# Hybrid RWKV and forgetting-attention layer with layer norms and squared-ReLU feed-forward

A Trainium2 kernel in Tile, and a series of changes to it. Each change is traced through the code, then its result is given.

The kernel projects 512 prompt and 128 sample tokens through w_in, runs eight RWKV head pairs and eight fox attention pairs, and then applies w_o, two layer norms and a squared-ReLU feed-forward. The mixing stage is written as Python generators: dense emits the projection units, and rwkv_half, fox and the other chains are resumed between them when the estimated clock in Products and their conditions allow it. TensorE instructions keep the order in which the code emits them, while the waits between engines and DMAs follow from the tracked accesses to each tile. Projections pass through DRAM tiles such as fscr and scr, and finished 128-row blocks pass through yscr. Afterwards first_columns gathers fifteen of the sixteen blocks into the high and low parts of yT, which reuse the slots of xT, and starts the w_o product; fox writes the last block into yT itself.

## The inputs

The reference program's inputs, by name, type and shape:

~~~text
x_prompt: float32 [1, 512, 2048]
x_sample: float32 [8, 16, 2048]
cache_fox_k: float32 [1, 8, 128, 16, 64]
cache_fox_v: float32 [1, 8, 128, 16, 64]
cache_fox_logf: float32 [1, 8, 128, 16]
state_rwkv_wkv: float32 [1, 8, 16, 64, 64]
state_rwkv_shift: float32 [1, 8, 1, 3360]
w_in: float32 [1, 2048, 7472]
rwkv_mu: float32 [1, 3360]
rwkv_w0: float32 [1, 1024]
rwkv_w2: float32 [1, 64, 1024]
rwkv_a0: float32 [1, 1024]
rwkv_a2: float32 [1, 64, 1024]
rwkv_g2: float32 [1, 160, 1024]
rwkv_k_k: float32 [1, 1024]
rwkv_k_a: float32 [1, 1024]
rwkv_r_k: float32 [1, 16, 64]
rwkv_lnx_g: float32 [1, 1024]
rwkv_lnx_b: float32 [1, 1024]
fox_b_f: float32 [1, 16]
fox_out_g: float32 [1, 1024]
w_o: float32 [1, 2048, 2048]
ln1_g: float32 [1, 2048]
ln1_b: float32 [1, 2048]
w_up: float32 [1, 2048, 8192]
w_down: float32 [1, 8192, 2048]
ln2_g: float32 [1, 2048]
ln2_b: float32 [1, 2048]
~~~

## The kernel

This version passes the check below. Parts that the changes do not touch are left out, as marked.

~~~python
import math
from contextlib import ExitStack
import numpy as np
import concourse.bass as bass
import concourse.tile as tile
from concourse import mybir
from concourse.masks import make_identity
from concourse._compat import with_exitstack
F32 = mybir.dt.float32
F32R = mybir.dt.float32r
BF16 = mybir.dt.bfloat16
AF = mybir.ActivationFunctionType
ALU = mybir.AluOpType
PSUM = bass.MemoryType.PSUM
DRAM = bass.MemoryType.DRAM
P = 128
D = 2048
KT = D // P
NP = 512
NS = 128
NT = NP + NS
HF = NT // 2
NTT = NT // P
RW = 1024
RPROJ = 3360
FOX0 = RPROJ
PTOT = 7472
DFF = 8192
NPAIR = 8
DB = 8
DS = 16
T = 64
NCH = NT // T
ALPHA = 2.0 ** 0.25
LN_EPS = 1e-5
GN_EPS = 64e-5
RMS_EPS = 1e-6
ATT_SCALE = 64 ** -0.5
DEC = math.exp(-0.5)
LN_SHIFT = 17
BIG = 1e37
EXT = 513 + 17 * 8
def constants():
# ... lines 44 to 70 left out
    parts["par"] = ((t2 % 32) // DS == t2 // 32) + 0 * p
    at, cols = {}, 0
    for k, v in parts.items():
        at[k] = (cols, v.shape[1])
        cols += v.shape[1]
    return np.ascontiguousarray(np.concatenate([np.asarray(v, np.float32) for v in parts.values()], 1)), at
NEXT = {
    "P0": (7.5, "128x128"),
    "A0": (6.8, "64x128"),
    "A1": (2.2, "128x128"),
    "A2": (9.8, "128x128"),
    "Z": (8.9, "64x128"),
    "bt": (3.2, "128x128"),
    "iq": (39.0, "32x32"),
    "ir": (1.6, "32x32"),
    "c0": (0.5, "64x64"),
    "x": (0.9, "64x64"),
    "u": (0.65, "128x64"),
    "u2": (0.0, "64x64"),
    "s": (0.4, "64x64"),
    "sa": (0.9, "64x64"),
    "ua": (2.4, "128x64"),
    "y": (0.6, "128x128"),
    "yq": (1.1, "128x128"),
    "end": (1.1, "128x128"),
    "sg": (0.0, "128x128"),
    "so": (1.7, "128x64"),
    "l0": (14.5, "16x128"),
    "F0": (2.8, "64x128"),
    "F0v": (0.0, "128x128"),
    "F1": (1.0, "128x128"),
    "p": (1.0, "128x128"),
    "pv": (2.0, "128x128"),
    "kc": (3.8, "128x32"),
    "sp": (1.1, "128x128"),
    "spv": (3.4, "128x128"),
    "o": (15.5, "128x128"),
    "sh": (1.5, "128x128"),
    "gg": (9.2, "128x128"),
    "s1": (2.7, "64x128"),
    "s2": (5.3, "64x128"),
}
SCAN = ("c0", "s", "sa", "x", "u", "ua", "u2")
class Chain:
    def __init__(self, gen, pe):
        self.gen, self.pe, self.at, self.label, self.cond, self.done = gen, pe, 0.0, None, None, False
        self.step()
    def step(self):
        self.pe.log.append((self.pe.count, self.label))
        try:
            got = next(self.gen)
        except StopIteration:
            self.done, self.label = True, "done"
            return
        self.label, self.cond, since = (got + (None,))[:3] if isinstance(got, tuple) else (got, None, None)
        wait, self.tile = NEXT[self.label]
        self.at = (self.pe.clock if since is None else since) + wait
    def ready(self):
        return not self.done and self.pe.clock >= self.at and (self.cond is None or self.cond())
class Products:
    def __init__(self, pe):
        self.pe, self.clock, self.count, self.log = pe, 0.0, 0, []
    def matmul(self, out, lhsT, rhs, start, stop, **more):
        n = rhs.free_size()
        big = lhsT.free_size() > 64 and lhsT.shape[0] > 64
        self.clock += (n + 32) / 2400 if rhs.dtype == F32R else max(4 * n / 2400, 0.19 if big else 0.05)
        self.count += 1
        self.pe.matmul(out, lhsT=lhsT, rhs=rhs, start=start, stop=stop, **more)
    def transpose(self, out, in_, identity):
        self.clock += 0.11
        self.count += 1
        self.pe.transpose(out, in_, identity)
@with_exitstack
def hybrid_layer_kernel(
# ... lines 145 to 147 left out
    ln1_g, ln1_b, w_up, w_down, ln2_g, ln2_b, table,
    y_prompt, y_sample, p_k, p_v, p_logf, p_wkv, p_shift, s_k, s_v, s_logf, s_wkv, s_shift,
):
    nc = tc.nc
    V, A, G, SY = nc.vector, nc.scalar, nc.gpsimd, nc.sync
    PE = Products(nc.tensor)
    ctx.enter_context(tc.manual_schedule(engines={mybir.EngineType.PE}))
    w_in, w_o, w_up, w_down = w_in[0], w_o[0], w_up[0], w_down[0]
    const = ctx.enter_context(tc.tile_pool(name="const", bufs=1))
    act = ctx.enter_context(tc.tile_pool(name="act", bufs=1))
    dram = ctx.enter_context(tc.tile_pool(name="dram", bufs=1, space=DRAM))
    pd = ctx.enter_context(tc.tile_pool(name="pd", bufs=3, space=PSUM))
    pq = ctx.enter_context(tc.tile_pool(name="pq", bufs=5, space=PSUM))
    def bank(name):
        return pq.tile([P, 512], F32, tag="pq", name=name)
    def dbank(name):
        return pd.tile([P, 512], F32, tag="pd", name=name)
# ... lines 165 to 167 left out
    keep = const.tile([P, kept], F32, name="keep")
    SY.dma_start(keep, table[:, :kept])
    mix = ExitStack()
    tabs = mix.enter_context(tc.tile_pool(name="tabs", bufs=1))
    tab = tabs.tile([P, split_at - kept], F32, name="tab")
    SY.dma_start(tab, table[:, kept:split_at])
    tab16 = tabs.tile([P, table.shape[1] - split_at], BF16, name="tab16")
    G.dma_start(tab16, table[:, split_at:])
    def cst(name):
        o, n = at[name]
        if o < kept:
            return keep[:, o:o + n]
        if o < split_at:
            return tab[:, o - kept:o - kept + n]
        return tab16[:, o - split_at:o - split_at + n]
# ... lines 183 to 185 left out
    def bc(ap, n, axis=1):
        shape = list(ap.shape)
        shape.insert(axis, n)
        return ap.unsqueeze(axis).to_broadcast(shape)
    def split(srcs, shape, name, b):
        raw = stg.tile(shape, F32, tag="raw", name=f"raw{name}", bufs=b[0])
        o = 0
        for src in srcs:
            n = src.shape[-1]
            SY.dma_start(raw[:, :, o:o + n], src)
            o += n
        hi = stg.tile(shape, F32R, tag="hi", name=f"hi{name}", bufs=b[1])
        lo = stg.tile(shape, F32R, tag="lo", name=f"lo{name}", bufs=b[2])
        A.activation(hi, raw, AF.Copy)
        V.tensor_tensor(out=lo, in0=raw, in1=hi.bitcast(F32), op=ALU.subtract)
        return hi, lo
    def three(out, lh, ll, rh, rl, start, stop, **more):
        PE.matmul(out, lhsT=lh, rhs=rh, start=start, stop=False, **more)
        PE.matmul(out, lhsT=lh, rhs=rl, start=False, stop=False, **more)
        PE.matmul(out, lhsT=ll, rhs=rh, start=False, stop=stop, **more)
    class Parts:
        def __init__(self, name):
            self.h, self.l = ([act.tile([P, 4, NT], F32R, tag=f"t{c}{g}", name=f"{name}{c}{g}") for g in range(4)]
                              for c in "hl")
        def hi(self, k):
            return self.h[k // 4][:, k % 4, :]
        def lo(self, k):
            return self.l[k // 4][:, k % 4, :]
# ... lines 214 to 226 left out
    xT = Parts("x")
    def transpose_split(src, t, a, name):
        for g in range(4):
            pt = bank(f"{name}{t}_{g}")
            for i in range(4):
                PE.transpose(pt[:, i * P:(i + 1) * P], src[:, (4 * g + i) * P:(4 * g + i + 1) * P], ident)
            p3 = pt.rearrange("p (i t) -> p i t", i=4)
            oh = a.h[g][:, :, t * P:(t + 1) * P]
            ol = a.l[g][:, :, t * P:(t + 1) * P]
            A.activation(oh, p3, AF.Copy)
            V.tensor_tensor(out=ol, in0=p3, in1=oh.bitcast(F32), op=ALU.subtract)
    def xrows(t):
        if t < 4:
            return x_prompt[0, t * P:(t + 1) * P, :]
        return x_sample.rearrange("b t d -> (b t) d")
    with tc.tile_pool(name="xin", bufs=NTT) as xin:
        for t in range(NTT):
            xt = xin.tile([P, D], F32, name="xt")
# ... lines 245 to 248 left out
    yscr = [dram.tile([P, NT], F32, name=f"yscr{k}") for k in range(KT)]
    scr = dram.tile([24, P, EXT], F32, name="scr")
    fscr = dram.tile([4 * NPAIR, P, NT], F32, name="fscr")
    lscr = dram.tile([3, P, NT], F32, name="lscr")
    cneg = dram.tile([16, NT], F32, name="cneg")
    cpos = dram.tile([16, NT], F32, name="cpos")
    ccum = dram.tile([DB, 16, P], F32, name="ccum")
    hscr = [dram.tile([P, D], F32, name=f"hscr{t}") for t in range(NTT)]
    ascr = [dram.tile([P, NT], F32, name=f"ascr{f}") for f in range(DFF // P)]
    par = mix.enter_context(tc.tile_pool(name="par", bufs=1, reuse_waits="tile"))
    wk = mix.enter_context(tc.tile_pool(name="wk", bufs=1, reuse_waits="tile"))
    stg = mix.enter_context(tc.tile_pool(name="stg", bufs=1, reuse_waits="tile"))
    prm = par.tile([P, 91], F32, name="prm")
    stT = par.tile([P, DB, 26], F32, name="stT")
    stE = par.tile([32, DB], F32, name="stE")
    shc = par.tile([P, 9, 26], F32, name="shc")
    she = par.tile([32, 9], F32, name="she")
    bf = par.tile([48, 1], F32, name="bf")
    dv = par.tile([P, 4, 8], F32, name="dv")
    lnb = par.tile([P, 2], F32, name="lnb")
# ... lines 269 to 271 left out
    WB, PB, LB, LOB, SB = 8, 4, 2, (2, 2, 2), (3, 2, 2)
    def half(name, rows=P, cols=HF, tag="w"):
        t = wk.tile([P, 336 if tag == "w" else HF], F32, tag=tag, name=name, bufs=WB if tag == "w" else PB)
        return t[:rows, :cols]
# ... lines 276 to 305 left out
    def pcol(kind, j):
        o = {"mu": 0, "w0": 27, "a0": 35, "k_k": 43, "k_a": 51, "r_k": 59, "g": 67, "b": 75, "og": 83}[kind]
        return prm[:, o + j:o + j + 1]
    def frames(c, n, pa, pb, name):
        e = wk.tile([P, EXT], F32, tag="ev", name=f"ev{name}", bufs=2)[:n]
        es = e[:, 513:].rearrange("p (b t) -> p b t", b=DB)
        G.memset(e[:, 0:1], 0.0)
        G.tensor_copy(es[:, :, 0], stT[:, :, c] if c < 26 else stE)
        A.activation(e[:, 1:HF + 1], pa[:n, :HF], AF.Copy)
        A.activation(e[:, HF + 1:513], pb[:n, 0:192], AF.Copy)
        A.activation(es[:, :, 1:17], pb[:n, 192:HF].rearrange("p (b t) -> p b t", b=DB), AF.Copy)
        last = shc[:, :, c] if c < 26 else she
        G.tensor_copy(last[:, 0:1], e[:, 512:513])
        G.tensor_copy(last[:, 1:9], es[:, :, 16])
        return e
# ... lines 321 to 340 left out
    def lora(i):
        c, name = 24 + i, ("lor", "sg1", "sg2")[i]
        n = P if c < 26 else 32
        def out(pa, pb):
# ... lines 345 to 354 left out
            if i == 2:
                fl.append(wk.tile([P, NT], F32, tag="oo", name="fl")[32:48])
# ... lines 357 to 360 left out
    def forget():
        def fh(name, tag, cols=NT):
            bufs = 2 if tag in ("f", "p") else 1
            return wk.tile([66 if tag[1:2] == "x" else P, cols], F32, tag=tag, name=name, bufs=bufs)[32:48]
# ... lines 365 to 377 left out
        cl = wk.tile([P, 4 * P], F32, tag="cc", name="cl", bufs=2)[:, :P].rearrange("p (b h) -> p b h", b=DB)
# ... lines 379 to 383 left out
        lf = wk.tile([P, 512], F32, tag="p", name="lf", bufs=2)[:, :80].rearrange("p (t h) -> p t h", h=16)
# ... lines 385 to 389 left out
        cc = wk.tile([P, 512], F32, tag="p", name="cct", bufs=2)[:, :P]
# ... lines 391 to 395 left out
        s0 = wk.tile([P, 512], F32, tag="pT", name="fs0")[32:48, :P]
# ... lines 397 to 407 left out
    def rsqrt(x, name, scale=1.0, bias=0.0, tag="w"):
        y = half(f"rq{name}", tag=tag)
        A.activation(y, x, AF.Ln, scale=scale)
        A.activation(y, y, AF.Exp, scale=-0.5, bias=bias)
        t = half(f"rn{name}", tag=tag)
        G.tensor_tensor(out=t, in0=y, in1=y, op=ALU.mult)
        V.tensor_tensor(out=t, in0=t, in1=x, op=ALU.mult)
        G.tensor_scalar(out=t, in0=t, scalar1=-0.5, scalar2=1.5, op0=ALU.mult, op1=ALU.add)
        V.tensor_tensor(out=y, in0=y, in1=t, op=ALU.mult)
        return y
    def c5(t):
        return t.rearrange("p (c t) -> p c t", c=5)
    def rwkv_half(idx):
# ... lines 421 to 423 left out
        if hf == 0:
            lw = wk.tile([P, P], F32, tag="lw", name=f"lw{j}")
# ... lines 426 to 468 left out
        vp = wk.tile([P, HF + 2 * T], F32, tag="vp", name=f"vp{nm}")
# ... lines 470 to 474 left out
        bv = wk.tile([P, HF], F32, tag="bv", name=f"bv{nm}", bufs=LB)
# ... lines 476 to 482 left out
        ec = wk.tile([P, HF], F32, tag="ec", name=f"ec{nm}", bufs=LB)
        A.activation(ec, cc, AF.Exp)
        A.activation(cc, cc, AF.Exp, scale=-1.0)
        ar = wk.tile([P, 5, 2, T], F32, tag="ar", name=f"ar{nm}", bufs=2)
        bk = wk.tile([P, 5, 2, T], F32, tag="bk", name=f"bk{nm}", bufs=2)
# ... lines 488 to 495 left out
        HS = [slice(0, 64), slice(64, 128)]
        LO = [slice(64, 96), slice(0, 32)]
        UP = [slice(96, 128), slice(32, 64)]
        yield "Z", lambda: st["scanned"] >= idx - 1
        z = wk.tile([P, 2, 5, P], F32, tag="z", name=f"z{nm}", bufs=2)
# ... lines 501 to 512 left out
        zd = wk.tile([P, 5, 32], F32, tag="zd", name=f"zd{nm}", bufs=2)
# ... lines 514 to 516 left out
        mt = wk.tile([P, 5, T], F32, tag="mt", name=f"mt{nm}", bufs=2)
        x = mt[:, :, 32:64]
        G.tensor_copy(x, bc(cst("unit"), 5))
        for s in range(31):
            w = 31 - s
            row = wk.tile([P, 5, 32], F32, tag="row", name=f"row{nm}_{s}", bufs=2)
            V.stream_shuffle(out=row[:, :, :w], in_=zd[:, :, s + 1:], mask=[s] * 32)
            tm = wk.tile([P, 5, 32], F32, tag="tm", name=f"tm{nm}_{s}", bufs=2)
# ... lines 525 to 530 left out
        bt = wk.tile([P, 5, P], F32, tag="bt", name=f"bt{nm}")
        uv = wk.tile([P, 5, 2, T], F32, tag="uv", name=f"uv{nm}")
# ... lines 533 to 550 left out
        x0t = wk.tile([P, 5, 32], F32, tag="x0t", name=f"x0t{nm}")
        V.transpose(out=x0t, in_=x)
        q = wk.tile([P, 5, 32], F32, tag="iq", name=f"iq{nm}")
# ... lines 554 to 576 left out
        S = st["S"]
        def fresh(c):
            cb = bank(f"c{nm}{c}")
            for h in range(2):
                PE.matmul(cb[HS[1 - h], 0:T], lhsT=z[HS[h], h, c, 0:T], rhs=uv[HS[h], c, h, :], start=True,
                          stop=hf == 0 and c == 0)
            return cb
        cb = fresh(0)
        for c in range(5):
            sample = c >= npr
            first = hf == 0 and c == 0
            if sample:
                g = c - npr
                am = wk.tile([P, 4, T], F32, tag="am", name=f"am{nm}{c}")
# ... lines 591 to 594 left out
            for h in range(2):
                if sample:
                    for b in range(4):
                        PE.matmul(cb[HS[1 - h], 0:T], lhsT=am[HS[h], b, :], rhs=s0T[HS[h], 4 * g + b, :],
                                  start=False, stop=b == 3)
                elif not first:
                    PE.matmul(cb[HS[1 - h], 0:T], lhsT=ar[HS[h], c, 0, :], rhs=S[HS[h], :], start=False, stop=True)
            xsb = wk.tile([P, T], F32, tag="xsb", name=f"xsb{nm}{c}", bufs=2)
            V.tensor_copy(xsb, cb[:, 0:T])
            yield "x"
            for h in range(2):
                PE.matmul(cb[HS[1 - h], T:2 * T], lhsT=mt[HS[1 - h], c, :], rhs=xsb[HS[1 - h], :], start=True, stop=True)
            for h in range(2):
                A.activation(uv[HS[1 - h], c, h, :], cb[HS[1 - h], T:2 * T], AF.Copy)
            if sample:
                ums = []
                for h in range(2):
                    um = wk.tile([P, 4, T], F32, tag=f"um{h}", name=f"um{nm}{c}{h}")
                    (V, G)[h].tensor_tensor(out=um, in0=bc(uv[:, c, h, :], 4),
                                            in1=cst("bsel").unsqueeze(2).to_broadcast([P, 4, T]), op=ALU.mult)
                    ums.append(um)
            yield "ua" if sample else "u"
            so = cb[:, 2 * T:6 * T]
            if not sample:
                for h in range(2):
                    PE.matmul(so[HS[h], 0:T], lhsT=bt[:, c, 64 * h:64 * h + 64], rhs=uv[:, c, h, :],
                              start=True, stop=True)
                Sn = wk.tile([P, T], F32, tag="S", name=f"S{nm}{c}", bufs=3)
                if first:
                    V.tensor_copy(Sn, so[:, 0:T])
                else:
                    V.scalar_tensor_tensor(out=Sn, in0=S, scalar=wt[:, c, :], in1=so[:, 0:T], op0=ALU.mult, op1=ALU.add)
            if sample:
                for h in range(2):
                    PE.matmul(so[HS[h], :], lhsT=bt[:, c, 64 * h:64 * h + 64],
                              rhs=ums[h].rearrange("p b v -> p (b v)"), start=True, stop=True)
            for h in range(2):
                PE.matmul(yb[HS[h], T * c:T * c + T], lhsT=uv[:, c, h, :], rhs=z[:, h, c, T:], start=True, stop=first)
            yield "u2"
            for h in range(2):
                if sample:
                    for b in range(4):
                        PE.matmul(yb[HS[h], T * c + DS * b:T * c + DS * b + DS], lhsT=s0T[HS[h], 4 * g + b, :],
                                  rhs=ar[HS[h], c, 1, DS * b:DS * b + DS], start=False, stop=b == 3)
                elif not first:
                    PE.matmul(yb[HS[h], T * c:T * c + T], lhsT=S[HS[h], :], rhs=ar[HS[h], c, 1, :],
                              start=False, stop=True)
            nb = fresh(c + 1) if c < 4 else None
            if sample:
                sg = s0T[:, 4 * g:4 * g + 4, :]
                V.tensor_tensor(out=sg, in0=so.rearrange("p (b v) -> p b v", b=4), in1=sg, op=ALU.add)
                we = c5(ec)[:, c, :].rearrange("p (b t) -> p b t", b=4)[:, :, DS - 1:DS]
                G.tensor_tensor(out=sg, in0=sg, in1=we.to_broadcast([P, 4, T]), op=ALU.mult)
            else:
                S = Sn
            cb = nb
        st["S"] = S
        st["scanned"] = idx + 1
        ys = half(f"ys{nm}", tag="wp")
        A.activation(ys, yb[:, :HF], AF.Copy)
        yield "y", lambda: st["posted"] >= idx
        lg = wk.tile([P, 2 * P], F32, tag="lg", name=f"lg{nm}")
        SY.dma_start(lg[:, 0:P], g2[0, 0:P, cs])
        SY.dma_start(lg[0:32, P:], g2[0, P:160, cs])
        yc = bank(f"yc{nm}")
        PE.matmul(yc[:, :HF], lhsT=bcent, rhs=ys, start=True, stop=True)
        sq = half(f"yq{nm}", tag="wp")
        A.activation(sq, yc[:, :HF], AF.Square)
        yield "yq"
        pt = bank(f"yv{nm}")
        PE.matmul(pt[:, :HF], lhsT=bmean, rhs=sq, start=True, stop=True)
# ... lines 666 to 674 left out
        SY.dma_start(gt, lscr[2, 0:32, o:o + HF])
        yield "gg"
        pt = bank(f"gg{nm}")
        PE.matmul(pt[:, :HF], lhsT=lg[:, 0:P], rhs=gs, start=True, stop=False)
# ... lines 679 to 684 left out
    def states(j):
        s0T = wk.tile([P, DB, T], F32, tag="s0T", name=f"s0T{j}")
        pt = None
        for g in range(2):
            s0 = wk.tile([64, 4, 2, T], F32, tag="s0", name=f"s0{j}{g}")
# ... lines 690 to 700 left out
    def finals(j, S, s0T):
# ... lines 702 to 704 left out
        so = wk.tile([P, 4, T], F32, tag="am", name=f"so{j}")[0:64, 0:2]
        A.activation(so, pt[0:64, 0:P].rearrange("p (h k) -> p h k", h=2), AF.Copy)
        SY.dma_start(p_wkv[0, 0, 2 * j:2 * j + 2].rearrange("h v k -> v h k"), so)
        for g in range(2):
# ... lines 709 to 711 left out
            sf = wk.tile([64, 4, 2, T], F32, tag="s0", name=f"sf{j}{g}")
# ... lines 713 to 716 left out
    def rkv(i, j):
        c = 8 * i + j
        name = f"{'rkv'[i]}{j}"
        def out(pa, pb):
            SY.dma_start(scr[c], frames(c, P, pa, pb, name))
        yield from features(w_in, [(c * P, P)], xT, name, 4, out, LOB)
    def full(name, rows=P):
        t = wk.tile([P, NT], F32, tag="f", name=name, bufs=2)
        return t[:rows, :]
    def foxin(i, j):
        c0 = FOX0 + (0, 1024, 2048, 3088)[i] + j * P
        def out(pa, pb):
            e = wk.tile([P, EXT], F32, tag="ev", name=f"fe{i}{j}", bufs=2)
            for pt, o in ((pa, 0), (pb, HF)):
                A.activation(e[:, o:o + HF], pt[:, :HF], AF.Tanh if i == 3 else AF.Copy,
                             scale=(-ATT_SCALE, 1.0, 1.0, 0.5)[i])
            if i == 3:
                G.tensor_scalar(out=e[:, :NT], in0=e[:, :NT], scalar1=0.5, scalar2=0.5, op0=ALU.mult, op1=ALU.add)
            SY.dma_start(fscr[4 * j + i], e[:, :NT])
        yield from features(w_in, [(c0, P)], xT, f"f{'qkvo'[i]}{j}", 4, out, LOB)
    def fox(j):
        q, kx = [], []
        for i, lst in ((0, q), (1, kx)):
            for h in range(2):
                t = wk.tile([66, NT], F32, tag=f"{'qk'[i]}x{h}", name=f"{'qk'[i]}x{j}{h}")
# ... lines 742 to 749 left out
        SY.dma_start(vT, fscr[4 * j + 2])
        yield "F0"
        vt = wk.tile([P, NTT, P], F32, tag="vt", name=f"vt{j}")
        def rows_out(src, po, so, t0):
            if t0 == 0:
                SY.dma_start(po[0, 0, :, 2 * j:2 * j + 2, :].rearrange("(i p) h d -> p i (h d)", p=P), src)
            else:
                SY.dma_start(so[0, :, :, 2 * j:2 * j + 2, :].rearrange("b t h d -> (b t) (h d)"), src[:, 0, :])
        for t0, n in ((0, 4), (4, 1)):
            pt = bank(f"fk{j}{t0}")
            for i in range(n):
                for h in range(2):
                    PE.transpose(pt[:, i * P + 64 * h:i * P + 64 * h + 64],
                                 kx[h][0:64, (t0 + i) * P:(t0 + i + 1) * P], ident[0:64, 0:64])
            kt = wk.tile([P, 4, P], F32, tag="cc", name=f"kt{j}{t0}", bufs=2)
            A.activation(kt[:, :n], pt[:, :n * P].rearrange("p (i d) -> p i d", i=n), AF.Copy)
            rows_out(kt[:, :n], p_k, s_k, t0)
        yield "F0v"
        for t0, n in ((0, 4), (4, 1)):
            pt = bank(f"fvt{j}{t0}")
            for i in range(n):
                PE.transpose(pt[:, i * P:(i + 1) * P], vT[:, (t0 + i) * P:(t0 + i + 1) * P], ident)
            V.tensor_copy(vt[:, t0:t0 + n], pt[:, :n * P].rearrange("p (i d) -> p i d", i=n))
            rows_out(vt[:, t0:t0 + n], p_v, s_v, t0)
        oo = wk.tile([P, NTT, 2, 64], F32, tag="oo", name=f"oo{j}")
        ls = wk.tile([P, 10], F32, tag="ls", name=f"ls{j}")
        ms = wk.tile([P, 10], F32, tag="ms", name=f"ms{j}")
        def softmax(pt, n, mask, i, h):
            p = wk.tile([P, 512], F32, tag="p", name=f"p{j}{i}{h}", bufs=2)
            nmx = wk.tile([P, 1], F32, tag="nmx", name=f"nmx{j}{i}{h}", bufs=4)
            V.tensor_tensor_reduce(out=p[:, :n], in0=pt[:, :n], in1=mask, scale=1.0, scalar=3e38,
                                   op0=ALU.add, op1=ALU.min, accum_out=nmx)
            A.activation(p[:, :n], p[:, :n], AF.Exp, scale=-1.0, bias=nmx, accum_out=ls[:, 2 * i + h:2 * i + h + 1])
            return p
        def turn(p, n, i, h):
            pt = bank(f"pT{j}{i}{h}")
            for b in range(n // P):
                PE.transpose(pt[:, b * P:(b + 1) * P], p[:, b * P:(b + 1) * P], ident)
            return pt
        def finish(ob, i, h):
            A.activation(oo[:, i, h, :], ob[:, 0:64], AF.Copy)
            jk = wk.tile([P, 64], F32, tag="jk", name=f"jk{j}{i}{h}")
            A.activation(jk, ob[:, 0:64], AF.Square, accum_out=ms[:, 2 * i + h:2 * i + h + 1])
        def scores(i, h):
            n = (i + 1) * P
            pt = bank(f"sc{j}{i}{h}")
            PE.matmul(pt[:, :n], lhsT=q[h][:, i * P:(i + 1) * P], rhs=kx[h][:, :n], start=True, stop=True)
            return softmax(pt, n, cst("causal")[:, 512 - n:], i, h)
        def norm(a, b):
            l, m = ls[:, 2 * a:2 * b], ms[:, 2 * a:2 * b]
            V.tensor_tensor(out=l, in0=l, in1=l, op=ALU.mult)
            V.tensor_scalar(out=l, in0=l, scalar1=RMS_EPS, scalar2=None, op0=ALU.mult)
            V.scalar_tensor_tensor(out=m, in0=m, scalar=1.0 / 64, in1=l, op0=ALU.mult, op1=ALU.add)
            G.tensor_tensor(out=m, in0=m, in1=mhalf[:, :2 * (b - a)], op=ALU.pow)
            of = oo[:, a:b].rearrange("p i h d -> p (i h) d")
            V.tensor_tensor(out=of, in0=of, in1=m.unsqueeze(2).to_broadcast([P, 2 * (b - a), 64]), op=ALU.mult)
        def turn_out(t0, n):
            pt = bank(f"yo{j}{t0}")
            for i in range(n):
                PE.transpose(pt[:, i * P:(i + 1) * P], oo[:, t0 + i].rearrange("p h d -> p (h d)"), ident)
            cs = slice(t0 * P, (t0 + n) * P)
            V.scalar_tensor_tensor(out=yo[:, cs], in0=sg[:, cs], scalar=pcol("og", j), in1=pt[:, :n * P],
                                   op0=ALU.mult, op1=ALU.mult)
            if j == NPAIR - 1:
                parts_y(KT - 1, yo[:, cs], t0 * P, (t0 + n) * P)
        yield "F1"
        todo = [(i, h) for i in range(4) for h in range(2)]
        nxt = scores(*todo[0])
        for t, (i, h) in enumerate(todo):
            n = (i + 1) * P
            p = nxt
            if t + 1 < len(todo):
                nxt = scores(*todo[t + 1])
            yield "p"
            pt = turn(p, n, i, h)
            pT = wk.tile([P, 512], F32, tag="pT", name=f"pT{j}{i}{h}")
            V.tensor_copy(pT[:, :n], pt[:, :n])
            yield "pv"
            ob = bank(f"ob{j}{i}{h}")
            for b in range(i + 1):
                PE.matmul(ob[:, 0:64], lhsT=pT[:, b * P:(b + 1) * P], rhs=vt[:, b, 64 * h:64 * h + 64],
                          start=b == 0, stop=b == i)
            finish(ob, i, h)
        norm(0, 4)
        yield "sg", lambda: ("fox", 3, j) in seen
        sg = full(f"sg{j}")
        SY.dma_start(sg, fscr[4 * j + 3])
        yo = full(f"yo{j}")
        sc = bank(f"ss{j}").rearrange("p (h k) -> p h k", h=2)
# ... lines 839 to 841 left out
        for g in range(2):
            ck = wk.tile([P, 4, P], F32, tag="cc", name=f"ck{j}{g}", bufs=2)
# ... lines 844 to 848 left out
            for h in range(2):
                kc = wk.tile([66, 4, P], F32, tag="kc", name=f"kc{j}{g}{h}", bufs=2)
                G.memset(kc[64:66], 1.0)
                SY.dma_start(kc[65:66], ccum[4 * g:4 * g + 4, 2 * j + h, :].unsqueeze(0))
                A.activation(kc[0:64], pt[64 * h:64 * h + 64, :].rearrange("p (b k) -> p b k", b=4), AF.Copy)
                qm = wk.tile([66, 2, 2, 32], F32, tag="qm", name=f"qm{j}{g}{h}", bufs=2)
                for a in range(2):
                    G.tensor_tensor(out=qm[:, :, a, :],
                                    in0=q[h][:, NP + 64 * g:NP + 64 * g + 64].rearrange("p (g r) -> p g r", g=2),
                                    in1=bc(cst("par")[:66, 32 * a:32 * a + 32], 2), op=ALU.mult)
                kcs.append(kc)
                qms.append(qm)
            yield "kc"
            for h in range(2):
                for b in range(4):
# ... lines 864 to 867 left out
        for g in range(2):
            cv = wk.tile([P, 4, P], F32, tag="cc", name=f"cv{j}{g}", bufs=2)
# ... lines 870 to 874 left out
        for h in range(2):
            yield "sp"
            pt = turn(ps[h], 2 * P, 4, h)
            pm = wk.tile([P, 4, 2, 32], F32, tag="pm", name=f"pm{j}{h}")
# ... lines 879 to 881 left out
            pT = wk.tile([P, 512], F32, tag="pT", name=f"pTs{j}{h}")
# ... lines 883 to 897 left out
    def lasts():
        yield "sh"
        for g, (r0, n) in enumerate(((0, 104), (104, 104), (208, 26))):
            pt = bank(f"sh{g}")
            PE.transpose(pt[:n, :P], shc.rearrange("p b c -> p (b c)")[:, r0:r0 + n], ident)
            so = wk.tile([P, 4 * T], F32, tag="am", name=f"sho{g}")[:104, :P]
            A.activation(so[:n], pt[:n, :P], AF.Copy)
            for b in range(n // 26):
                row = 4 * g + b
                dst = p_shift[0, 0, 0] if row == 0 else s_shift[0, row - 1, 0]
                SY.dma_start(dst[0:3328].rearrange("(c p) -> c p", p=P), so[26 * b:26 * b + 26, :])
        pt = bank("she")
        PE.transpose(pt[:9, :32], she, ident[:32, :32])
        so = wk.tile([P, 4 * T], F32, tag="am", name="shoe")[:9, :32]
        A.activation(so, pt[:9, :32], AF.Copy)
        SY.dma_start(p_shift[0, 0, :, 3328:], so[0:1, :])
        SY.dma_start(s_shift[0, :, 0, 3328:], so[1:9, :])
    FOXES = (0, 4, 4, 4, 4, 4, 4, 4)
    units = [("lora", 0), ("lora", 1), ("lora", 2)]
    fx = [("fox", i, j) for j in range(NPAIR) for i in range(4)]
    for j in range(NPAIR):
        units += [("rkv", i, j) for i in range(3)]
        units += fx[:FOXES[j]]
        fx = fx[FOXES[j]:]
    units += fx
    fns = {"lora": lora, "rkv": rkv, "fox": foxin}
    seen = set()
    def dense():
        for u in units:
            yield from fns[u[0]](*u[1:])
            seen.add(u)
    rw, fo, other = [], [], [Chain(params(), PE)]
    nr = nf = 0
    dn = dense()
    left = True
    visit = None
    HOLD = 4.0
    said = {"forget": False, "lasts": False}
    def live(cs):
        return [c for c in cs if not c.done]
    yT = begin = None
    po0 = []
    def parts_y(k, src, a, b):
        A.activation(yT.hi(k)[:, a:b], src, AF.Copy)
        V.tensor_tensor(out=yT.lo(k)[:, a:b], in0=src, in1=yT.hi(k)[:, a:b].bitcast(F32), op=ALU.subtract)
    def load_y(k):
        yt = wk.tile([P, NT], F32, tag=("ar", "bk")[k % 2], name=f"yt{k}", bufs=2)
        SY.dma_start(yt, yscr[k])
        parts_y(k, yt, 0, NT)
    def first_columns():
        nonlocal yT
        yT = Parts("y")
        for k in range(KT - 2):
            load_y(k)
        po0.extend([dbank(f"po0_{t}") for t in range(3)] + [bank(f"po0_{t}") for t in (3, 4)])
        for k in range(KT):
            if k == 2:
                while st["fox"] < NPAIR - 1:
                    PE.clock += 0.1
                    yield
                load_y(KT - 2)
            while k == KT - 1 and st["foxp"] < NPAIR:
                PE.clock += 0.1
                yield
            hi, lo = split([w_o[k * P:(k + 1) * P, 0:512].unsqueeze(1)], [P, 1, 512], f"o0_{k}", LOB)
            for t in range(NTT):
                ts = slice(t * P, (t + 1) * P)
                while k == KT - 1 and t == 4 and st["fox"] < NPAIR:
                    PE.clock += 0.1
                    yield
                three(po0[t], yT.hi(k)[:, ts], yT.lo(k)[:, ts], hi[:, 0, :], lo[:, 0, :], k == 0, k == KT - 1)
                yield
    while left or nr < 2 * NPAIR or nf < NPAIR or live(rw) or live(fo) or live(other):
        if nr < 2 * NPAIR and len(live(rw)) < 3 and all(("rkv", i, nr // 2) in seen for i in range(3)) \
                and ("lora", 2) in seen and st["zed"] >= nr:
            rw.append(Chain(rwkv_half(nr), PE))
            nr += 1
        if nf < NPAIR and not live(fo) and said["forget"] and not live(other[:2]) and all(("fox", i, nf) in seen for i in range(3)):
            fo.append(Chain(fox(nf), PE))
            nf += 1
        if not said["forget"] and ("lora", 2) in seen:
            said["forget"] = True
            other.append(Chain(forget(), PE))
        if not said["lasts"] and st["final"] == NPAIR:
            said["lasts"] = True
            other.append(Chain(lasts(), PE))
        can = [c for c in live(rw) + live(fo) + live(other) if c.ready()]
        busy = any(c.label in SCAN for c in live(rw))
        if can and (visit or len(can) > 1 or not left
                    or any(c.label in SCAN or PE.clock - c.at >= (HOLD if busy else 1.0) for c in can)):
            c = next((c for c in can if c.tile == visit), can[0])
            visit = c.tile
            c.step()
            continue
        visit = None
        if left:
            left = next(dn, True) is None
        elif begin is None and st["final"] == NPAIR and not live(other):
            begin = first_columns()
        if left or (begin is not None and next(begin, True) is None):
            continue
        PE.clock += 0.1
    for _ in begin or first_columns():
        pass
    mix.close()
    accp = ctx.enter_context(tc.tile_pool(name="accp", bufs=1, reuse_waits="tile"))
    c11p = ctx.enter_context(tc.tile_pool(name="c11p", bufs=1, reuse_waits="tile"))
    ln = ExitStack()
    stg = ln.enter_context(tc.tile_pool(name="stg2", bufs=1, reuse_waits="tile"))
    acc = [accp.tile([P, D], F32, name=f"acc{t}") for t in range(NTT)]
    lnp = ln.enter_context(tc.tile_pool(name="ln1", bufs=2, reuse_waits="tile"))
    def tokens(w, r0, nk, n0, th, tl, k0, pts, first, last, name, tiles=range(NTT)):
        hi, lo = split([w[r0:r0 + nk * P, n0:n0 + 512].rearrange("(k p) f -> p k f", p=P)], [P, nk, 512], name, SB)
        for t in tiles:
            for kk in range(nk):
                k = k0 + kk
                th_k = th(k)[:, t * P:(t + 1) * P]
                tl_k = tl(k)[:, t * P:(t + 1) * P]
                three(pts[t], th_k, tl_k, hi[:, kk, :], lo[:, kk, :], first and kk == 0, last and kk == nk - 1)
    lst = [lnp.tile([P, 4, 6], F32, name=f"lst{t}", bufs=1) for t in range(NTT)]
    def add_x(n, t, pt):
        a = acc[t][:, n * 512:(n + 1) * 512]
        xz = lnp.tile([P, 512], F32, tag="xz", name=f"xz{n}{t}", bufs=3)
        SY.dma_start(xz, xrows(t)[:, n * 512:(n + 1) * 512])
        V.scalar_tensor_tensor(out=a, in0=xz, scalar=ALPHA, in1=pt, op0=ALU.mult, op1=ALU.add)
        V.bn_stats(out=lst[t][:, n, :], in_=a)
    def layer_norm(z, st, g, b, pool, name):
        mv = pool.tile([P, 2], F32, tag="lnmv", name=f"lnmv{name}", bufs=2)
        V.bn_aggr(out=mv, in_=st)
        rs = pool.tile([P, 2], F32, tag="lnrs", name=f"lnrs{name}", bufs=2)
        V.tensor_scalar(out=rs[:, 0:1], in0=mv[:, 1:2], scalar1=LN_EPS, scalar2=None, op0=ALU.add)
        G.tensor_tensor(out=rs[:, 0:1], in0=rs[:, 0:1], in1=mhalf[:, 0:1], op=ALU.pow)
        V.scalar_tensor_tensor(out=rs[:, 1:2], in0=mv[:, 0:1], scalar=-1.0, in1=rs[:, 0:1], op0=ALU.mult, op1=ALU.mult)
        for o in range(0, D, 1024):
            c = slice(o, o + 1024)
            A.activation(z[:, c], z[:, c], AF.Identity, scale=rs[:, 0:1], bias=rs[:, 1:2])
            V.tensor_tensor(out=z[:, c], in0=z[:, c], in1=g[:, c], op=ALU.mult)
            G.tensor_tensor(out=z[:, c], in0=z[:, c], in1=b[:, c], op=ALU.add)
# ... lines 1036 to 1047 left out
    g1 = lnp.tile([P, D], F32, name="g1", bufs=1)
    SY.dma_start(g1, ln1_g.to_broadcast([P, D]))
    b1 = lnp.tile([P, D], F32, name="b1", bufs=1)
# ... lines 1051 to 1062 left out
    stg = up.enter_context(tc.tile_pool(name="stgu", bufs=1, reuse_waits="tile"))
    cmbp = up.enter_context(tc.tile_pool(name="cmb", bufs=1, reuse_waits="tile"))
    NCK = DFF // 512
    KH = KT // 2
    EARLY = 3
    HOMES = {"11": ((c11p, "c11h"), (c11p, "c11l")), "21": ((act, "th0"), (act, "tl0")), "22": ((act, "th1"), (act, "tl1")),
             "t1": ((act, "th2"), (act, "tl2")), "t2": ((act, "th3"), (act, "tl3")), "t3": ((cmbp, "t3h"), (cmbp, "t3l")),
             "t4": ((cmbp, "t4h"), (cmbp, "t4l"))}
    H = {b: [pool.tile([P, KH, HF], F32R, tag=tag, name=f"h{b}{c}") for (pool, tag), c in zip(home, "hl")]
         for b, home in HOMES.items()}
    def turn_h(pt, k, second):
        cs = slice(k * P, (k + 1) * P)
        if second:
            PE.transpose(pt[:, 0:64], acc[2][64:128, cs], ident[64:128, 64:128])
            PE.transpose(pt[:, 64:192], acc[3][:, cs], ident)
            PE.transpose(pt[:, 192:320], acc[4][:, cs], ident)
        else:
            PE.transpose(pt[:, 0:128], acc[0][:, cs], ident)
            PE.transpose(pt[:, 128:256], acc[1][:, cs], ident)
            PE.transpose(pt[:, 256:320], acc[2][0:64, cs], ident[0:64, 0:64])
        return pt[:, :HF]
    def first_tokens(b, k0):
        for k in range(KH):
            pt = turn_h(bank(f"h{b}_{k}"), k0 + k, False)
            oh, ol = (x[:, k, :] for x in H[b])
            A.activation(oh, pt, AF.Copy)
            V.tensor_tensor(out=ol, in0=pt, in1=oh.bitcast(F32), op=ALU.subtract)
    def sums(k):
# ... lines 1091 to 1094 left out
        two = [stg.tile([P, 2, HF], F32, tag="s", name=f"t{n}_{k}", bufs=4) for n in range(2)]
# ... lines 1096 to 1109 left out
    def quarter(name):
        t = stg.tile([P, 2, HF], F32, tag="s", name=name, bufs=4)
        return t.rearrange("p n t -> p (n t)")[:, :4 * P].rearrange("p (k f) -> p k f", k=4)
    def parts_w(src, name):
        hi = stg.tile([P, 4, P], F32R, tag="hi", name=f"hi{name}", bufs=3)
        lo = stg.tile([P, 4, P], F32R, tag="lo", name=f"lo{name}", bufs=2)
        A.activation(hi, src, AF.Copy)
        V.tensor_tensor(out=lo, in0=src, in1=hi.bitcast(F32), op=ALU.subtract)
        return hi, lo
    def product(pt, ws, b, start, name):
        bh, bl = H[b]
        for q in range(2):
            hi, lo = parts_w(ws[q], f"{name}{q}")
            for kk in range(4):
                k = 4 * q + kk
                three(pt[:, :HF], hi[:, kk, :], lo[:, kk, :], bh[:, k, :], bl[:, k, :], start and k == 0, k == KH - 1, skip_group_check=True)
    def relu_square(c):
        V.scalar_tensor_tensor(out=c, in0=c, scalar=0.0, in1=c, op0=ALU.max, op1=ALU.mult)
    def first_block(o, pt):
        A.activation(o, pt[:, :HF], AF.Relu)
        G.tensor_tensor(out=o, in0=o, in1=o, op=ALU.mult)
    xe = stg.tile([P, 5, HF], F32, tag="o", name="xe")
# ... lines 1132 to 1161 left out
    def load_w(i):
        rw = []
        for q in range(2):
            r = accp.tile([P, 2, 4, 2 * P], F32, tag=f"acc{(2 * i + q) % 4}", name=f"rw{i}_{q}")
            for j in range(2):
                r0 = (8 * j + 4 * q) * P
                SY.dma_start(r[:, j], w_up[r0:r0 + 4 * P, 2 * i * P:2 * i * P + 2 * P].rearrange("(k p) f -> p k f", p=P))
            rw.append(r)
        return rw
    def pair(i, rw):
        w = {(a, b): [r[:, b, :, a * P:(a + 1) * P] for r in rw] for a in range(2) for b in range(2)}
        if i > EARLY and i % 2:
            o = stg.tile([P, 5, HF], F32, tag="o", name=f"o{i}")
        else:
            o = accp.tile([P, 5, HF], F32, tag="acc4", name=f"o{i}")
# ... lines 1177 to 1220 left out
    stg = ctx.enter_context(tc.tile_pool(name="stgd", bufs=1, reuse_waits="tile"))
    tmpp = ctx.enter_context(tc.tile_pool(name="tmpp", bufs=2, reuse_waits="tile"))
    acc = [accp.tile([P, D], F32, tag=f"acc{t}", name=f"acd{t}") for t in range(NTT)]
    for t in range(NTT):
        SY.dma_start(acc[t], hscr[t])
    SLOTS = (HOMES["11"], HOMES["21"], HOMES["22"], HOMES["t1"], HOMES["t2"])
    ah, al = {}, {}
    def hidden(g):
        hi, lo = (pool.tile([P, 4, NT], F32R, tag=tag, name=f"a{c}{g}")
                  for (pool, tag), c in zip(SLOTS[g % len(SLOTS)], "hl"))
        for n in range(4):
            f = 4 * g + n
            ra = stg.tile([P, NT], F32, tag="ra", name=f"ra{f}", bufs=3)
            SY.dma_start(ra, ascr[f])
            ah[f], al[f] = hi[:, n, :], lo[:, n, :]
            A.activation(ah[f], ra, AF.Copy)
            V.tensor_tensor(out=al[f], in0=ra, in1=ah[f].bitcast(F32), op=ALU.subtract)
# ... lines 1238 to 1258 left out
    eh = [(stg if n == 3 else act).tile([P, 2, 2, 512], F32R, tag=f"{'ht'[n < 3]}{'h' if n < 3 else 'e'}{n}", name=f"eh{n}")
          for n in range(4)]
    g2b, b2b = (act.tile([P, D], F32, tag=f"tl{n}", name=f"gb{n}") for n in range(2))
    def end_weights(n):
        raw = stg.tile([P, 2, 512], F32, tag="raw", name=f"rawe{n}", bufs=SB[0])
        SY.dma_start(raw, w_down[last:, n * 512:(n + 1) * 512].rearrange("(k p) f -> p k f", p=P))
        A.activation(eh[n][:, 0], raw, AF.Copy)
        V.tensor_tensor(out=eh[n][:, 1], in0=raw, in1=eh[n][:, 0].bitcast(F32), op=ALU.subtract)
# ... lines 1267 to 1269 left out
    junk = act.tile([P, D], F32, tag="tl2", name="junk")
    for t in range(NTT):
# ... lines 1272 to 1274 left out
        st = tmpp.tile([P, 4, 6], F32, tag="st", name=f"st{t}", bufs=2)
        mv = tmpp.tile([P, 4], F32, tag="mv", name=f"mv{t}", bufs=2)
# ... lines 1277 to 1312 left out
_INS = ['x_prompt', 'x_sample', 'cache_fox_k', 'cache_fox_v', 'cache_fox_logf', 'state_rwkv_wkv', 'state_rwkv_shift',
        'w_in', 'rwkv_mu', 'rwkv_w0', 'rwkv_w2', 'rwkv_a0', 'rwkv_a2', 'rwkv_g2', 'rwkv_k_k', 'rwkv_k_a', 'rwkv_r_k',
        'rwkv_lnx_g', 'rwkv_lnx_b', 'fox_b_f', 'fox_out_g', 'w_o', 'ln1_g', 'ln1_b', 'w_up', 'w_down', 'ln2_g', 'ln2_b']
_OUTS = [(1, 512, 2048), (8, 16, 2048),
         (1, 1, 512, 16, 64), (1, 1, 512, 16, 64), (1, 1, 512, 16), (1, 1, 16, 64, 64), (1, 1, 1, 3360),
         (1, 8, 16, 16, 64), (1, 8, 16, 16, 64), (1, 8, 16, 16), (1, 8, 16, 64, 64), (1, 8, 1, 3360)]
def kernel(**inputs):
# ... lines 1320 to 1323 left out
    for name in _INS:
        a = np.ascontiguousarray(inputs[name])
        arrays[f"in_{name}_dram"] = a
        args.append(nc.dram_tensor(f"in_{name}_dram", a.shape, mybir.dt.from_np(a.dtype), kind="ExternalInput").ap())
    a = constants()[0]
    arrays["in_table_dram"] = a
    args.append(nc.dram_tensor("in_table_dram", a.shape, F32, kind="ExternalInput").ap())
    for i, shape in enumerate(_OUTS):
        args.append(nc.dram_tensor(f"out_{i}_dram", shape, F32, kind="ExternalOutput").ap())
# ... lines 1333 to 1337 left out
~~~

## The check

Each version is built for the chip and then run in the instruction-level simulator with its race detector on. The run must end, and the outputs must be finite and agree with the reference within bounds. A version can fail by a data race (a PSUM bank conflict among them), a semaphore race, a deadlock, NaN or inf, wrong values, a read of memory that it has not written, or a refusal by the build. The simulator fills memory that was never written with NaN and refuses most reads of bytes that still belong to an earlier tile. Tile gives a tile its slot at its first write; tiles of one tag take their slots in the order in which the code first writes them, while other ready work may be reordered; a deadlock over slots is found when the kernel is built.

## Change 1, to the kernel above

~~~diff
--- before.py
+++ after.py
@@ -770,7 +770,11 @@
             for i in range(n):
                 PE.transpose(pt[:, i * P:(i + 1) * P], vT[:, (t0 + i) * P:(t0 + i + 1) * P], ident)
             V.tensor_copy(vt[:, t0:t0 + n], pt[:, :n * P].rearrange("p (i d) -> p i d", i=n))
-            rows_out(vt[:, t0:t0 + n], p_v, s_v, t0)
+            for src, po, so in ((kt, p_k, s_k), (vt[:, t0:t0 + n], p_v, s_v)):
+                if t0 == 0:
+                    SY.dma_start(po[0, 0, :, 2 * j:2 * j + 2, :].rearrange("(i p) h d -> p i (h d)", p=P), src)
+                else:
+                    SY.dma_start(so[0, :, :, 2 * j:2 * j + 2, :].rearrange("b t h d -> (b t) (h d)"), src[:, 0, :])
         oo = wk.tile([P, NTT, 2, 64], F32, tag="oo", name=f"oo{j}")
         ls = wk.tile([P, 10], F32, tag="ls", name=f"ls{j}")
         ms = wk.tile([P, 10], F32, tag="ms", name=f"ms{j}")
@@ -831,7 +835,6 @@
                           start=b == 0, stop=b == i)
             finish(ob, i, h)
         norm(0, 4)
-        yield "sg", lambda: ("fox", 3, j) in seen
         sg = full(f"sg{j}")
         SY.dma_start(sg, fscr[4 * j + 3])
         yo = full(f"yo{j}")
~~~

The change replaces the rows_out call in the second loop of fox with inline stores of both kt and vt, and removes the "sg" yield. Two things are to be checked: whether the kt stored in the second loop holds the rows that belong to each t0, and whether fscr[4 * j + 3] is stored before fox(j) loads it into sg.

The first loop leaves the name `kt` bound to its last trip, (t0, n) = (4, 1). That trip runs `A.activation(kt[:, :n], ...)`, so of the four 128-column blocks of this [P, 4, P] tile only block 0 is written, and it holds the sample rows. The second loop makes no kt. Its first trip has t0 = 0 and sends all of `kt`, no longer cut to `[:, :n]`, to the 512 prompt rows of p_k.

That DMA reads blocks 1 to 3, which are 384 columns the tile never wrote. wk is opened after the `xin` pool has ended, so its slots can lie over space that xt tiles held. Of the cc tiles printed before it, `cl` in forget is used only in its first 128 columns, so in that slot blocks 1 to 3 still belong to xt tiles; in the slot of the first kt they would belong to that kt. A chip would store stale data. Block 0 is wrong as well: sample rows would overwrite prompt rows 0 to 127.

The fox gate still tests only `range(3)`. With the "sg" yield gone, no printed condition puts the store of `fscr[4 * j + 3]` before its load, a second risk. That load stands after the eight score trips in the code, and pair 0 likely breaks at kt first.

Verdict: it reads memory that it has not written, or goes out of bounds.

Result: the version read memory that it had not written, or went out of bounds.

~~~text
RuntimeError: Attempt to read data for sbuf tensor kt04_2896 (id: 440) accessed memory that's potentially conflicting with
  - xt_124 (line 244, id: 18)
  - xt_155 (line 244, id: 19)
~~~

## Change 2, to the kernel above

This one passes the check and is taken as given; a later change starts from it.

~~~diff
--- before.py
+++ after.py
@@ -947,15 +947,10 @@
     def first_columns():
         nonlocal yT
         yT = Parts("y")
-        for k in range(KT - 2):
+        for k in range(KT - 1):
             load_y(k)
         po0.extend([dbank(f"po0_{t}") for t in range(3)] + [bank(f"po0_{t}") for t in (3, 4)])
         for k in range(KT):
-            if k == 2:
-                while st["fox"] < NPAIR - 1:
-                    PE.clock += 0.1
-                    yield
-                load_y(KT - 2)
             while k == KT - 1 and st["foxp"] < NPAIR:
                 PE.clock += 0.1
                 yield
~~~

## Change 3, to the kernel above

~~~diff
--- before.py
+++ after.py
@@ -763,9 +763,6 @@
                                  kx[h][0:64, (t0 + i) * P:(t0 + i + 1) * P], ident[0:64, 0:64])
             kt = wk.tile([P, 4, P], F32, tag="cc", name=f"kt{j}{t0}", bufs=2)
             A.activation(kt[:, :n], pt[:, :n * P].rearrange("p (i d) -> p i d", i=n), AF.Copy)
-            rows_out(kt[:, :n], p_k, s_k, t0)
-        yield "F0v"
-        for t0, n in ((0, 4), (4, 1)):
             pt = bank(f"fvt{j}{t0}")
             for i in range(n):
                 PE.transpose(pt[:, i * P:(i + 1) * P], vT[:, (t0 + i) * P:(t0 + i + 1) * P], ident)
~~~

The change merges the key and value transpose loops of fox into one, removing the "F0v" yield and the rows_out call on kt. Two things are to be checked: whether every row of p_k and s_k is still stored for each pair, and whether vT is loaded and a pq slot is free when its transposes follow those of kx in the same iteration.

In the printed code p_k and s_k appear as store targets in one line only, `rows_out(kt[:, :n], p_k, s_k, t0)`. For t0 = 0 it sent four blocks of 128 prompt rows to p_k, and for t0 = 4 it sent one block of sample rows to s_k, two heads for each of the eight pairs. The merged loop still fills kt by `A.activation`, but nothing reads it afterwards. The remaining call, `rows_out(vt[:, t0:t0 + n], p_v, s_v, t0)`, serves the values alone. Thus neither key output, of shapes (1, 1, 512, 16, 64) and (1, 8, 16, 16, 64), receives a row for any pair.

vT is loaded by `SY.dma_start(vT, fscr[4 * j + 2])` before `yield "F0"`, and the transposes wait on that tile's write. The fk bank is read by one activation and the fvt bank by one `V.tensor_copy`. Neither needs a later TensorE instruction, so both pq slots come free. This place holds.

The attention still reads kx directly and keeps its values. The key outputs stay memory that was never written, which the simulator fills with NaN.

Verdict: it produces NaN or inf.

Result: the version produced NaN or inf.

~~~text
output 0 (1, 512, 2048): relative error 3.823e-06 (under 2e-2 is asked for); farthest at (0, 154, 2047): -0.5146448612213135 for -0.5147051811218262
output 1 (8, 16, 2048): relative error 3.362e-06 (under 2e-2 is asked for); farthest at (1, 13, 1918): -3.634465217590332 for -3.6344144344329834
output 2 (1, 1, 512, 16, 64): relative error nan (under 2e-2 is asked for); farthest at (0, 0, 0, 0, 0): nan for 0.8565424084663391; 524288 of 524288 elements are not finite
output 3 (1, 1, 512, 16, 64): relative error 8.288e-07 (under 2e-2 is asked for); farthest at (0, 0, 224, 0, 49): 3.2195067405700684 for 3.2194972038269043
output 4 (1, 1, 512, 16): relative error 2.854e-06 (under 2e-2 is asked for); farthest at (0, 0, 72, 14): -0.47581344842910767 for -0.47581738233566284
[cut]
~~~

## Change 4, on top of change 2

~~~diff
--- before.py
+++ after.py
@@ -93,7 +93,6 @@
     "y": (0.6, "128x128"),
     "yq": (1.1, "128x128"),
     "end": (1.1, "128x128"),
-    "sg": (0.0, "128x128"),
     "so": (1.7, "128x64"),
     "l0": (14.5, "16x128"),
     "F0": (2.8, "64x128"),
@@ -831,7 +830,6 @@
                           start=b == 0, stop=b == i)
             finish(ob, i, h)
         norm(0, 4)
-        yield "sg", lambda: ("fox", 3, j) in seen
         sg = full(f"sg{j}")
         SY.dma_start(sg, fscr[4 * j + 3])
         yo = full(f"yo{j}")
@@ -947,7 +945,7 @@
     def first_columns():
         nonlocal yT
         yT = Parts("y")
-        for k in range(KT - 1):
+        for k in range(KT - 2):
             load_y(k)
         po0.extend([dbank(f"po0_{t}") for t in range(3)] + [bank(f"po0_{t}") for t in (3, 4)])
         for k in range(KT):
@@ -967,7 +965,7 @@
                 and ("lora", 2) in seen and st["zed"] >= nr:
             rw.append(Chain(rwkv_half(nr), PE))
             nr += 1
-        if nf < NPAIR and not live(fo) and said["forget"] and not live(other[:2]) and all(("fox", i, nf) in seen for i in range(3)):
+        if nf < NPAIR and not live(fo) and said["forget"] and not live(other[:2]) and all(("fox", i, nf) in seen for i in range(4)):
             fo.append(Chain(fox(nf), PE))
             nf += 1
         if not said["forget"] and ("lora", 2) in seen:
~~~

The change removes the "sg" yield and its NEXT entry, makes a fox chain wait for all four input units, and shortens the load loop of first_columns to range(KT - 2). Two things are to be checked: whether fscr[4 * j + 3] is stored before fox(j) loads sg, and whether every yT block that three reads, k = KT - 2 included, has been written by parts_y.

The out function of foxin ends in `SY.dma_start(fscr[4 * j + i], e[:, :NT])`, and dense reaches `seen.add(u)` only when `yield from fns[u[0]](*u[1:])` has returned. The gate now asks for `range(4)`, so the store for i = 3 is in the code before `Chain(fox(nf), PE)` is built. The sg load follows it on the same tracked DRAM tile and waits for its completion. This place holds without the yield.

yT has sixteen blocks, four to a tile. The load loop is now `range(KT - 2)`, k = 0 to 13, and the version it starts from has no other `load_y` call. Block 15 comes from `parts_y(KT - 1, ...)` inside fox. No printed line writes block 14.

The product loop still runs `for k in range(KT)`. At k = 14, t = 0, the first matmul of `three` takes `yT.hi(14)`, which is `h[3][:, 2, :]`. The tag th3 has one slot, which xT's high part held before, so these 2,560 bytes per partition still belong to that older tile. A chip would multiply stale parts of x by w_o.

Verdict: it reads memory that it has not written, or goes out of bounds.

Result: the version read memory that it had not written, or went out of bounds.

~~~text
RuntimeError: Attempt to read data for sbuf tensor yh3_18093 (id: 3137) accessed memory that's potentially conflicting with
  - xh3_83 (line 207, id: 12)
~~~
